# A change to a kernel

A Trainium2 kernel in raw Bass. Each change is traced through the code before it is run; then its result is given, and at the end why.

## The inputs

From the reference program:

~~~python
D_MODEL = 1024
BATCH = 1
SEQ = 256
DEPTH = 2
DEC_BATCH = 1
DEC_SEQ = 64
PAST_LEN = 512
CHUNK = 64
N_EVEN = (DEPTH + 1) // 2
N_ODD = DEPTH // 2
EPS = 1e-6
A_HEADS = 8
A_HEAD_DIM = 64
A_W = A_HEADS * A_HEAD_DIM
IDX_HEADS = 4
IDX_DIM = 64
TOPK_MAX = 256
Q_BLOCK = 64
N_BUCKETS = 32
MAX_DISTANCE = 128
B_HEADS = 4
B_KEY_DIM = 64
B_VAL_DIM = 128
B_KW = B_HEADS * B_KEY_DIM
B_VW = B_HEADS * B_VAL_DIM
B_GATE_RANK = 16
B_GATE_TAU = 16.0
C_HEADS = 8
C_HEAD_DIM = 128
C_W = C_HEADS * C_HEAD_DIM
CONV_WIDTH = 4
CONV_CH = 3 * C_W
D_FF = 2816
EVEN_SIZES = (A_W, A_W, A_W, IDX_HEADS * IDX_DIM, IDX_DIM, IDX_HEADS, B_KW, B_KW, B_VW, B_VW, B_GATE_RANK)
EVEN_IN = 3 * A_W + IDX_HEADS * IDX_DIM + IDX_DIM + IDX_HEADS + 2 * B_KW + 2 * B_VW + B_GATE_RANK
ODD_SIZES = (CONV_CH, C_W, C_HEADS, C_HEADS)
ODD_IN = CONV_CH + C_W + 2 * C_HEADS
kernel_name = 'streaming_dsa_gla_gdn_macaron_step'
~~~

The reference program's inputs, by name, type and shape:

~~~text
x_prompt: float32 [1, 256, 1024]
x_sample: float32 [1, 64, 1024]
cache_attn_k: float32 [1, 1, 512, 8, 64]
cache_attn_v: float32 [1, 1, 512, 8, 64]
cache_idx_k: float32 [1, 1, 512, 64]
state_gla: float32 [1, 1, 4, 64, 128]
state_delta: float32 [1, 1, 8, 128, 128]
state_conv: float32 [1, 1, 3, 3072]
ffn_norm: float32 [2, 2, 1024]
ffn_w_gate: float32 [2, 2, 1024, 2816]
ffn_w_up: float32 [2, 2, 1024, 2816]
ffn_w_down: float32 [2, 2, 2816, 1024]
mix_norm: float32 [2, 1024]
ev_w_in: float32 [1, 1024, 3412]
ev_q_norm: float32 [1, 64]
ev_k_norm: float32 [1, 64]
rel_bias: float32 [32, 8]
ev_gate_w2: float32 [1, 16, 256]
ev_gate_b2: float32 [1, 256]
ev_gla_norm: float32 [1, 128]
ev_w_out: float32 [1, 1024, 1024]
od_w_in: float32 [1, 1024, 4112]
od_conv_w: float32 [1, 4, 3072]
od_a_log: float32 [1, 8]
od_dt_bias: float32 [1, 8]
od_norm: float32 [1, 128]
od_w_out: float32 [1, 1024, 1024]
~~~

## The kernel

This version passes the check below. Parts that the changes do not touch are left out, as marked.

~~~python
from contextlib import ExitStack
import concourse.bass as bass
from concourse import mybir
ALU = mybir.AluOpType
ACT = mybir.ActivationFunctionType
F32 = mybir.dt.float32
F32R = mybir.dt.float32r
AX = mybir.AxisListType.X
P = 128
D = 1024
KT = D // P
TP, TS = 256, 64
T = TP + TS
ARENA_N = 52968
RB_N = 29300
CH = 64
NCH = T // CH
PAST = 512
FF = 2816
FT = FF // P
# ... lines 21 to 26 left out
IDX_H, IDX_D, IDX_PAIRS = 4, 64, 2
# ... lines 28 to 31 left out
C_H, C_D, C_PAIRS = 8, 128, 4
N_BUCKETS, MAX_DIST = 32, 128
REL0 = NK_S - 1
REL_N = 640
EV = {}
# ... lines 37 to 41 left out
EV_LOADS = [[(EV["qi"], 128), (EV["qi"] + 128, 128)], [(EV["ki"], 68), (EV["ab"], 16)]]
# ... lines 43 to 46 left out
N_EV = 2 * len(EV_LOADS)
OD_TILES = list(range(8, 16)) + list(range(0, 8)) + list(range(16, 32))
N_OD = len(OD_TILES)
GU_FFN = [0, 22 + 14, 22 + 14 + 22, 22 + 14 + 22 + 22 + 16]
GU_EV = 22
GU_OD = 80
# ... lines 53 to 57 left out
def bucket_runs():
    def bucket(rel):
        n, half = abs(rel), N_BUCKETS // 2
# ... lines 61 to 73 left out
def build(nc, I, O):
    with ExitStack() as ctx:
        def sb(name, shape):
            return ctx.enter_context(nc.sbuf_tensor(name, shape, F32))
        def sem(name):
            return ctx.enter_context(nc.semaphore(name))
# ... lines 80 to 83 left out
        def place(name, *dims):
            at = placed[0]
            n_ = 1
            for d in dims:
                n_ *= d
            placed[0] = at + (n_ + 7) // 8 * 8
            assert placed[0] <= ARENA_N
            return nc.alloc_sbuf_tensor_at(name, [P, *dims], F32, offset=arena_at + 4 * at), at
        def rounded(name, at, *dims):
            return nc.alloc_sbuf_tensor_at(name, [P, *dims], F32R, offset=arena_at + 4 * at)
# ... lines 94 to 100 stand in the diff
        ones, _ = place("ones", P)
        cols, _ = place("cols", 226)
        rs, _ = place("rs", 1280)
        oT = hT[:, :, :]
        h_hi = rounded("h_hi", hT_at, KT, T)
# ... lines 106 to 111 stand in the diff
        def banks(b, m, n):
            return PS[:, b * 512:(b + m) * 512].rearrange("p (a c) -> p a c", a=m)[:, :, 0:n]
        def view(t, at, *dims):
            n = 1
            for d in dims:
                n *= d
            flat = t[:, at:at + n]
            if len(dims) == 1:
                return flat
            names = "abcd"[:len(dims)]
            return flat.rearrange(f"p ({' '.join(names)}) -> p {' '.join(names)}",
                                  **{n_: d for n_, d in zip(names, dims)})
# ... lines 124 to 126 left out
        qbd = view(RA, 0, NCH, A_PAIRS, P)
        qibd = view(RA, 2560, NCH, IDX_PAIRS, P)
        pT = view(RA, 3840, 5, 512)
# ... lines 130 to 135 stand in the diff
        e_b = view(RA, 3840 + 1920, 2, T)
        dwi = view(RA, 6400, 10, CH)
        n = SPLIT_N
        rstd = view(RB, n, T); n += T
# ... lines 140 to 160 left out
        bd_at = n
# ... lines 162 to 165 left out
        kwtok = view(RB, n, 3, 68); n += 204
# ... lines 167 to 170 left out
        qm = view(RB, n, B_PAIRS, T); n += 640
# ... lines 172 to 177 stand in the diff
        ktok = view(RB, 0, 3, 512)
        rX3 = view(RB, l_at, 2, 256)
        rX2 = view(RB, l_at + 512, 2, 192)
        rYS = view(RB, l_at + 896, 2, NK_S)
        rY1 = view(RB, l_at + 2048, 2, 128)
# ... lines 183 to 190 left out
        Dm = view(RB, n, NCH, C_PAIRS, P); n += 2560
# ... lines 192 to 198 stand in the diff
        colG = view(RB, n, 2, NCH, C_PAIRS); n += 40
# ... lines 200 to 221 left out
        Rr = view(RA, 6144, C_PAIRS, P)
        S_odd = view(RA, 0, C_H, P)
        S_sample = view(RA, 1024, C_H, P)
# ... lines 225 to 232 stand in the diff
        gated = view(rs, 640, 2, T)
# ... lines 234 to 241 left out
        def growv(i):
            return rows8[:, i, :]
# ... lines 244 to 247 left out
        C_FFN, C_MIX, C_GLA, C_OD, C_B2, C_QN, C_KN = 0, 32, 48, 49, 50, 52, 53
        C_CONV, C_ST = 54, 150
        gu_loaded = [sem("gu_loaded0"), sem("gu_loaded1")]
        dn_loaded = [sem("dn_loaded0"), sem("dn_loaded1")]
        gu_half, gu_done = sem("gu_half"), sem("gu_done")
        dn_half, dn_done = sem("dn_half"), sem("dn_done")
# ... lines 254 to 260 stand in the diff
        params_in, x_in, caches_in, small_in, out_sem = (sem(s) for s in (
            "params_in", "x_in", "caches_in", "small_in", "out_sem"))
        pool_step, dve_step, act_step = sem("pool_step"), sem("dve_step"), sem("act_step")
        pro_pe, pro_evac = sem("pro_pe"), sem("pro_evac")
        scratch = nc.dram_tensor("bias_rows", (A_H, CH, REL_N), F32, kind="Internal").ap()
        def gu_source(n):
# ... lines 267 to 273 left out
            if GU_EV <= n < GU_EV + len(EV_LOADS):
                tiles = EV_LOADS[n - GU_EV]
# ... lines 276 to 297 left out
        def halves_before(f, c):
            return 2 * ((FT + KT) * f + c)
        def gu_free(n):
# ... lines 301 to 307 stand in the diff
                    return lo_done, halves_before(f, FT + n - DN_FFN[f] + 1)
            return dn_done, n + 1
        X_FFN = [0, 16, 24, 40]
# ... lines 311 to 321 stand in the diff
                 "vt_evac t1 u1_pe u1_evac bm y_pe y_evac t_pe u_pe t_upd u_upd cs_pe cs_evac eg qe ks_pe r_ready "
                 "vn_pe vn_evac o_pe s_pe s_upd osq osum orecip orstd osp zt og states ds_in gexp spread")
        o = {k: sem("od_" + k) for k in names.split()}
        block = ctx.enter_context(nc.Block())
        @block.sync
        def _(sp):
            def load_gu(n):
                if n >= 2:
                    sp.wait_ge(*gu_free(n - 2))
                for dst, src in gu_source(n):
                    sp.dma_start(dst, src).then_inc(gu_loaded[n % 2], 16)
# ... lines 333 to 360 left out
            sp.dma_start(kcn, I["cache_attn_k"][0, 0].rearrange("(t p) h d -> p t (h d)", p=P)).then_inc(caches_in, 16)
            sp.dma_start(vcache, I["cache_attn_v"][0, 0].rearrange("(t p) h d -> p t (h d)", p=P)).then_inc(caches_in, 16)
            sp.dma_start(ipn, I["cache_idx_k"][0, 0].rearrange("(t p) d -> p t d", p=P)).then_inc(caches_in, 16)
            sp.dma_start(Sg5,
                         I["state_gla"][0, 0].rearrange("(a b) d e -> a (b d) e", b=2).rearrange("a q e -> q a e")).then_inc(caches_in, 16)
            sp.dma_start(w2[0:B_RANK, :], I["ev_gate_w2"][0]).then_inc(caches_in, 16)
# ... lines 367 to 391 stand in the diff
        @block.tensor
        def _(pe):
            mm, tr = pe.matmul, pe.transpose
# ... lines 395 to 408 left out
            def norm(r):
                if r == 0:
                    pe.wait_ge(pro_evac, 7)
                    for k in range(KT):
                        if k % 2 == 0:
                            pe.wait_ge(sq_done, k // 2 + 1)
                        ins = mm(bank(6, T), ones[:, :], squares[:, k, :], start=(k == 0), stop=(k == KT - 1))
                else:
                    pe.wait_ge(total_ready, r)
                    ins = mm(bank(6, T), ones[:, :], total, start=True, stop=True)
                ins.then_inc(norm_sum, 1)
            def block_product(out, slot, at, hi, lo, first, last):
                w_hi, w_lo = w_parts[:, slot, 0, at:at + P], w_parts[:, slot, 1, at:at + P]
# ... lines 422 to 456 left out
            def project_out(base_dn, base_x):
                for m in range(KT):
# ... lines 459 to 461 left out
                    pe.wait_ge(x_upd, base_x + 1 + m)
                    for k in range(KT):
# ... lines 464 to 478 stand in the diff
                pe.wait_ge(caches_in, 16 * 5)
                for p in range(A_PAIRS):
                    for kt in range(4):
                        ins = tr(bank(p)[:, kt * P:(kt + 1) * P], kcn[:, kt, p * P:(p + 1) * P], ident[:, :])
                    ins.then_inc(s["kct_pe"], 1)
                for kt in range(4):
# ... lines 485 to 494 stand in the diff
                        raw_scores_x()
# ... lines 496 to 498 left out
                        raw_scores_y()
# ... lines 500 to 506 stand in the diff
                        gate()
# ... lines 508 to 511 left out
                pe.wait_ge(s["pv_evac"], 5)
                project_out(DN_EV, X_EV)
            def key_token_rows():
                pe.wait_ge(s["ev_evac"], T_KI + 1)
# ... lines 516 to 518 left out
                ins.then_inc(s["kw_pe"], 1)
            def raw_scores_x():
                pe.wait_ge(s["idx_prep"], 1)
                for b, bk in ((3, 4), (2, 5)):
# ... lines 523 to 552 stand in the diff
                    pe.wait_ge(squared, p + 1)
                    ins = mm(bank(4 + p, T), halves[:, :], sqE[:, p, :], start=True, stop=True)
                ins.then_inc(done, 1)
            def gate():
                pe.wait_ge(s["qk_recip"], 2)
                for j in range(2):
                    ins = mm(bank(4 + j, T), w2[0:B_RANK, j * P:(j + 1) * P], pr[0:B_RANK, T_AB, :], start=True, stop=True)
                ins.then_inc(s["gate_pe"], 1)
# ... lines 561 to 606 left out
            def attention():
# ... lines 608 to 669 left out
                scores(4)
# ... lines 671 to 685 stand in the diff
                        gate_rows(0)
# ... lines 687 to 699 left out
                value_rows((4,))
# ... lines 701 to 706 stand in the diff
                    for c in range(NCH):
                        at = (w * NCH + c) * 8
                        ins = tr(bank(6)[0:CH, at:at + 8], growv(2 + w)[0:C_H, c * CH:(c + 1) * CH], ident[0:C_H, 0:C_H])
# ... lines 710 to 821 left out
            def recurrence():
# ... lines 823 to 866 left out
                for t in range(24):
                    if t == 0:
                        pe.wait_ge(o["s_upd"], NCH)
                    b, at = (t // 4, t % 4) if t < 16 else (6 + (t - 16) // 4, t % 4)
# ... lines 871 to 894 left out
        def _(sc):
            act_ = sc.activation
            steps = [0]
            def link(ins):
                steps[0] += 1
                ins.then_inc(act_step, 1)
                sc.wait_ge(act_step, steps[0])
            def copy(out, in_, scale=1.0):
                return act_(out, in_, ACT.Copy, scale=scale)
# ... lines 904 to 930 left out
            def split_gate_up(f, slot, c, i):
# ... lines 932 to 945 left out
                for j in range(2):
                    copy(w_parts[:, slot, 0, j * 1024:(j + 1) * 1024], gu[:, slot, j * 1024:(j + 1) * 1024])\
                        .then_inc(hi_done, 1)
            def split_down(f, slot, m, i):
# ... lines 950 to 953 left out
                else:
                    sc.wait_ge(gu_done, GU_FFN[f] + FT - 1 + m)
# ... lines 956 to 961 stand in the diff
                    act_(tanh_g[:, slot, :], gated[:, slot, :], ACT.Tanh, scale=0.5).then_inc(tanh_done, 1)
                if f == 0:
                    sc.wait_ge(pro_evac, 7)
                    for j in range(4):
                        act_(squares[:, 2 * j:2 * j + 2, :], xT[:, 2 * j:2 * j + 2, :], ACT.Square).then_inc(sq_done, 1)
                sc.wait_ge(x_upd, x_base + 2)
                for k in range(KT):
                    copy(h_hi[:, k, :], xT[:, k, :], cols[:, gain + k:gain + k + 1]).then_inc(h_hi_done, 1)
# ... lines 970 to 982 left out
                    split_down(f, 1, 1, i)
# ... lines 984 to 989 stand in the diff
                sc.wait_ge(s["kct_pe"], 5)
# ... lines 991 to 999 stand in the diff
                            copy(dst, bank(t % 4, T).rearrange("p (c t) -> p c t", t=CH)).then_inc(s["ev_evac"], 1)
# ... lines 1001 to 1020 stand in the diff
                            act_(sqE[:, p, :], pr[:, T_K + p, :], ACT.Square).then_inc(s["ksq"], 1)
                        sc.wait_ge(s["qk_recip"], 1)
                        act_(rs[:, 0:4 * T], rs[:, 0:4 * T], ACT.Sqrt).then_inc(s["qk_rstd"], 1)
                    if l == 11:
                        sc.wait_ge(s["qk_recip"], 2)
                        act_(rs[:, 0:4 * T], rs[:, 0:4 * T], ACT.Sqrt).then_inc(s["qk_rstd"], 1)
                sc.wait_ge(s["g_neg"], 1)
# ... lines 1028 to 1079 left out
                turned(3)
                exps(4)
# ... lines 1082 to 1087 stand in the diff
                        if t >= 4:
                            sc.wait_ge(o["conv"], t - 3)
                        copy(qp[:, t % 4, 3:259], bank(t % 4, TP))
                        copy(qp[:, t % 4, 262:326], bank(t % 4)[:, TP:T]).then_inc(o["evac"], 1)
                    else:
                        copy(zT[:, t - 24, :], bank(t % 4, T)).then_inc(o["evac"], 1)
                def silu_tanh(t):
# ... lines 1095 to 1097 left out
                    act_(th2[:, t % 2, :], cring[:, t % 4, :], ACT.Tanh, scale=0.5).then_inc(o["th"], 1)
                def square(g):
# ... lines 1100 to 1102 left out
                    act_(sq4, group(g), ACT.Square).then_inc(o["sq"], 1)
# ... lines 1104 to 1117 stand in the diff
                        sc.wait_ge(o["cols_ready"], 1)
                        act_(egc, colG[:, 0, :, :], ACT.Exp).then_inc(o["gexp"], 1)
                    if t in (6, 8):
                        half = t // 2 - 3
                        sc.wait_ge(o["row_pe"], half + 1)
                        act_(expG[:, 4 * half:4 * half + 4, :], banks(4, 4, T), ACT.Exp).then_inc(o["eg"], 1)
# ... lines 1124 to 1190 left out
            def epilogue():
                for i in range(3):
                    n_ = P if i < 2 else TS
                    for half in range(2):
                        sc.wait_ge(pro_pe, 7 + 2 * i + half + 1)
# ... lines 1196 to 1200 left out
            even()
# ... lines 1202 to 1208 stand in the diff
            epilogue()
        @block.vector
        def _(ve):
            tt, ts, stt, cp = ve.tensor_tensor, ve.tensor_scalar, ve.scalar_tensor_tensor, ve.tensor_copy
            steps = [0]
            def link(ins):
                steps[0] += 1
                ins.then_inc(dve_step, 1)
                ve.wait_ge(dve_step, steps[0])
            def mean_square_recip(r):
                ve.wait_ge(norm_sum, r + 1)
# ... lines 1220 to 1230 stand in the diff
                    w = slice(j * raw.shape[2] // 2, (j + 1) * raw.shape[2] // 2)
                    ve.wait_ge(hi_done, halves_before(f, c) + 1 + j + 4 * i)
                    tt(w_parts[:, slot, 1, w], half, w_parts[:, slot, 0, w].bitcast(F32), ALU.subtract).then_inc(lo_done, 1)
            def ffn(f, gain):
                act_hi_32 = act_hi[:, :].bitcast(F32)
                mids = (2 * FT + KT) * f
                def activate(slot, c, i):
# ... lines 1238 to 1249 left out
                    cp(act_hi[:, cols_], gated[:, slot, :]).then_inc(act_mid, 1)
                    ve.wait_ge(act_mid, mids + 2 + 2 * c + 4 * i)
                    tt(act_lo[:, cols_], gated[:, slot, :], act_hi_32[:, cols_], ALU.subtract).then_inc(act_split, 1)
                def residual(slot, m, i):
                    ve.wait_ge(dn_done, DN_FFN[f] + 1 + m + 2 * i)
                    tt(tanh_g[:, slot, :], bank(4 + slot, T), rstd, ALU.mult).then_inc(act_mid, 1)
                    ve.wait_ge(act_mid, mids + 2 * FT + 1 + m + 2 * i)
                    xm = xf[:, m * T:(m + 1) * T] if type(i) is int else xf[:, bass.ds(2 * T * i + T * m, T)]
# ... lines 1258 to 1264 stand in the diff
                mean_square_recip(NORM_FFN[f])
                activate(0, 0, 0)
                with ve.Fori(0, FT // 2 - 1) as i:
# ... lines 1268 to 1283 left out
            def residual(base_dn):
                for m in range(KT):
                    ve.wait_ge((dn_half, dn_done)[m % 2], half_count(base_dn, m))
                    tt(xT[:, m, :], bank(4 + m % 2, T), xT[:, m, :], ALU.add).then_inc(x_upd, 1)
            def half_count(base_dn, m):
                if m % 2:
# ... lines 1290 to 1298 stand in the diff
                for par in range(2):
                    h = slice(par * IDX_D, (par + 1) * IDX_D)
# ... lines 1301 to 1303 left out
                ins.then_inc(s["idx_prep"], 1)
                ve.wait_ge(s["kw_pe"], 1)
# ... lines 1306 to 1315 left out
                tt(dwi, istk.unsqueeze(1).to_broadcast([P, 10, CH]),
                   wcol.rearrange("p c a -> p (c a)").unsqueeze(2).to_broadcast([P, 10, CH]), ALU.mult)\
                    .then_inc(s["dwi_ready"], 1)
# ... lines 1319 to 1322 left out
                def penalty(pen, work):
                    ts(pen[0:CH, :], work, TAKEN, -BIG, ALU.not_equal, ALU.mult)
# ... lines 1325 to 1342 stand in the diff
                    ve.wait_ge(summed, 1)
                    link(ts(view(rs, 0, 4, T), banks(4, 4, T), 1.0 / A_D, EPS, ALU.mult, ALU.add))
                    ve.reciprocal(rs[:, 0:4 * T], rs[:, 0:4 * T]).then_inc(s["qk_recip"], 1)
                left = TOP_S // 8 - TOP_P // 8
# ... lines 1347 to 1353 stand in the diff
                        ins = stt(qbd[h, :, p, par * CH:(par + 1) * CH],
                                  pr[h, T_Q + p, :].rearrange("p (c t) -> p c t", t=CH), cols[h, C_QN:C_QN + 1],
                                  rs[h, p * T:(p + 1) * T].rearrange("p (c t) -> p c t", t=CH), ALU.mult, ALU.mult)
                        ins.then_inc(s["q_ready"], 1)
                ve.wait_ge(s["q_ready"], 8)
# ... lines 1359 to 1379 left out
                tt(gdm.rearrange("p a (c t) -> p (a c) t", t=CH), g4, g4[:, :, CH // 2:CH // 2 + 1].to_broadcast([P, 10, CH]),
                   ALU.subtract)
# ... lines 1382 to 1388 stand in the diff
                    for p in range(B_PAIRS):
# ... lines 1390 to 1394 left out
                stt(qm, pr[:, T_QB:T_QB + 2, :], B_K ** -0.5, gdm, ALU.mult, ALU.mult).then_inc(s["bds_ready"], 1)
# ... lines 1396 to 1483 left out
            def odd():
                g = [growv(i)[0:C_H, :] for i in range(4)]
# ... lines 1486 to 1492 stand in the diff
                link(ts(g[3], g[3], 1.0, None, ALU.add))
# ... lines 1494 to 1500 left out
                def conv(t):
# ... lines 1502 to 1509 left out
                    for j in range(1, 4):
                        at = C_CONV + 24 * j + tile_
# ... lines 1512 to 1515 left out
                def silu(t):
                    ve.wait_ge(o["th"], t + 1)
                    part, h = OD_TILES[t] // 8, OD_TILES[t] % 8
# ... lines 1519 to 1660 left out
            ve.sem_inc(x_upd, 2)
            ve.sem_inc(act_done, 2)
            ve.sem_inc(act_split, 2)
            split(0, gu, 0, 0, 0)
            ffn(0, C_FFN)
# ... lines 1666 to 1672 stand in the diff
        def _(po):
            steps = [0]
            def link(ins):
                steps[0] += 1
                ins.then_inc(pool_step, 1)
                po.wait_ge(pool_step, steps[0])
            def store(dst, src):
                po.dma_start(dst, src).then_inc(out_sem, 16)
# ... lines 1681 to 1708 left out
            def squares_of(r, x_base):
                for k in range(KT):
                    po.wait_ge(x_upd, x_base - KT + k + 3)
# ... lines 1712 to 1714 left out
                    else:
                        ins = po.tensor_tensor(total, xT[:, k, :], xT[:, k, :], ALU.mult)
# ... lines 1717 to 1732 stand in the diff
                store(O[f"s_attn_{name}"][0, 0].rearrange("p h d -> p (h d)"), tok[0:TS, 2, :])
# ... lines 1734 to 1737 left out
            po.wait_ge(x_upd, X_FFN[1] + 2)
# ... lines 1739 to 1752 left out
            for i in range(6):
                m = 1 << i
                part = lev[:, i, :].rearrange("p (n r) -> p n r", r=2 * m)[:, :, 0:m]
# ... lines 1756 to 1761 left out
                    link(ins)
# ... lines 1763 to 1768 stand in the diff
                for c in range(NCH):
# ... lines 1770 to 1803 left out
    ins = {name: nc.dram_tensor(f"in_{name}", arrays[f"in_{name}"].shape, F32, kind="ExternalInput").ap()
           for name in INPUTS}
# ... lines 1806 to 1809 left out
~~~

## The check

Each version is built for the chip and then run in the instruction-level simulator with its race detector on. The run must end, and the outputs must be finite and agree with the reference within bounds. A version can fail by a data race, a semaphore race, a deadlock, NaN or inf, wrong values, a read of memory that it has not written, or a refusal by the build. The simulator fills memory that was never written with NaN and refuses most reads of bytes that still belong to an earlier tile.

## Change 1, to the kernel above

~~~diff
--- before.py
+++ after.py
@@ -94,7 +94,7 @@
         xT, _ = place("xT", KT, T)
         hT, hT_at = place("hT", KT, T)
         gu, _ = place("gu", 2, 2048)
-        dn, _ = place("dn", 2, FT * 128)
+        dn, dn_at = place("dn", 2, FT * 128)
         RA, RA_at = place("RA", 7040)
         RB, RB_at = place("RB", RB_N)
         ident, _ = place("ident", P)
@@ -106,6 +106,7 @@
         act_hi = rounded("act_hi", RA_at, FT * T)
         h_lo = rounded("h_lo", RB_at, KT, T)
         act_lo = rounded("act_lo", RB_at + KT * T, FT * T)
+        w_mix = rounded("w_mix", dn_at, 2, 2, KT * P)
         w_parts = rounded("w_parts", RB_at + (KT + FT) * T, 2, 2, FT * P)
         def bank(b, n=512, at=0):
             return PS[:, b * 512 + at:b * 512 + at + n]
@@ -130,6 +131,7 @@
         workX = view(RA, 3840, 256)
         workY = view(RA, 3840 + 256, 576)
         sqE = view(RA, 3840 + 1280, 4, T)
+        h32_even = view(RA, 3840, KT, T)
         gx = view(RA, 3840, 2, T)
         gx2 = view(RA, 3840 + 640, 2, T)
         e_mid_n = view(RA, 3840 + 1280, 2, T)
@@ -172,6 +174,7 @@
         pen3 = view(RB, n, 256); n += 256
         pen1 = view(RB, n, 128); n += 128
         assert n <= SPLIT_N, n
+        h_lo_even = rounded("h_lo_even", RB_at + bd_at, KT, T)
         vtok = view(RB, high_at + 2048, 3, 512)
         penS = view(RB, high_at + 2048 + 1536, NK_S)
         pen2 = view(RB, high_at + 2048 + 1536 + NK_S, 192)
@@ -192,7 +195,6 @@
         lev = view(RB, n, 6, P); n += 768
         maskI = view(RB, n, P); n += P
         maskS = view(RB, n, P); n += P
-        wab = view(RB, n, 8, 16); n += 128
         rows8 = view(RB, n, 4, T); n += 4 * T
         gl = view(RB, n, C_H, NCH); n += C_H * NCH
         es8 = view(RB, n, C_H, NCH); n += C_H * NCH
@@ -225,8 +227,11 @@
         sqO = view(RA, 2048, 512)
         zth = view(RA, 2560, 8, T)
         cring = view(RA, 0, 4, 323)
-        sq4 = view(RA, 2560, 4 * T)
-        th2 = view(RA, 3840, 2, 323)
+        sq4 = view(RA, 1292, 4 * T)
+        th2 = view(RA, 2572, 2, 323)
+        wab = view(RA, 3224, KT, 40)
+        h32_odd = view(RA, 0, KT, T)
+        h_lo_odd = rounded("h_lo_odd", RA_at + 4480, KT, T)
         vbx = pr[:, T_VB:T_VB + 4, :].rearrange("p a b -> p (a b)").rearrange("p (a c e) -> p a c e", a=2, e=P)
         ytok = view(RA, 0, 3, D)
         tanh_g = view(rs, 0, 2, T)
@@ -254,7 +259,8 @@
         x_upd = sem("x_upd")
         scaled, tanh_done, act_mid, act_done, act_split = (sem(s) for s in (
             "scaled", "tanh_done", "act_mid", "act_done", "act_split"))
-        hi_done, lo_done, h_hi_done = sem("hi_done"), sem("lo_done"), sem("h_hi_done")
+        hi_done, lo_done, h_hi_done, h_made = sem("hi_done"), sem("lo_done"), sem("h_hi_done"), sem("h_made")
+        mix_hi, mix_lo, mix_half = sem("mix_hi"), sem("mix_lo"), sem("mix_half")
         sq_done, total_ready, norm_sum, norm_recip, norm_rstd, h_ready = (sem(s) for s in (
             "sq_done", "total_ready", "norm_sum", "norm_recip", "norm_rstd", "h_ready"))
         consts = sem("consts")
@@ -301,7 +307,9 @@
             for f in range(4):
                 if GU_FFN[f] <= n < GU_FFN[f] + FT:
                     return lo_done, halves_before(f, n - GU_FFN[f] + 1)
-            return gu_done, n + 1
+            return mix_lo, mix_halves(n) + 4
+        def mix_halves(n):
+            return 4 * (n - GU_EV) if n < GU_OD else 2 * N_EV + 4 * (n - GU_OD)
         def dn_free(n):
             for f in range(4):
                 if DN_FFN[f] <= n < DN_FFN[f] + KT:
@@ -311,11 +319,11 @@
         X_EV, X_OD = 8, 32
         NORM_FFN = [0, 2, 3, 5]
         NORM_EV, NORM_OD = 1, 4
-        names = ("ev_evac kct_pe kct_evac kw_pe kw_evac idx_prep rawX rawX_used combX combX_used rawY rawY_used combY "
-                 "combY_used dwi_ready qsq ksq qsum ksum qk_recip qk_rstd q_ready k_ready gate_pe gate_used g_neg "
-                 "g_ln g_args g_exps bds_ready zero_q zero_bd ktr ktok_evac vtr vtok_evac ga_pe abd_ready vp_pe vp_evac "
+        names = ("ev_evac kct_pe kct_evac kw_pe kw_evac idx_prep raw raw_used comb "
+                 "comb_used dwi_ready qsq ksq qsum ksum qk_recip qk_rstd q_ready k_ready gate_pe gate_used g_neg "
+                 "g_ln g_args g_exps bds_ready zero ktr ktok_evac vtr vtok_evac ga_pe abd_ready vp_pe vp_evac "
                  "kl_pe kl_evac su_pe sg_ready go_pe go_evac gsq gsum grecip grstd sil_t ob_ready qk_pe l_done nmx "
-                 "exps_done p_ready pt_pe pt_evac pv_pe pv_evac bias_out bias_in zero_qi")
+                 "exps_done p_ready pt_pe pt_evac pv_pe pv_evac bias_out bias_in")
         s = {k: sem("ev_" + k) for k in names.split()}
         names = ("evac ab_in ab_pe conv th silu zero_v masks g1 g2 g_rows col_pe cols_ready row_pe "
                  "row_used dexp sq sum recip rstd kq_ready kk_pe kk_used kt_evac vt_pe "
@@ -367,25 +375,29 @@
             ffn(0, GU_EV)
             for l in range(2, len(EV_LOADS)):
                 load_gu(GU_EV + l)
+            load_gu(GU_FFN[1])
+            load_gu(GU_FFN[1] + 1)
+            sp.wait_ge(gu_done, GU_EV + len(EV_LOADS))
             load_dn(DN_EV)
             load_dn(DN_EV + 1)
-            load_gu(GU_FFN[1])
-            load_gu(GU_FFN[1] + 1)
             load_dn(DN_EV + 2)
             load_dn(DN_EV + 3)
             ffn(1, GU_FFN[2])
             sp.wait_ge(x_upd, X_FFN[1] + 2)
             sp.wait_ge(out_sem, 16 * 8)
-            sp.dma_start(wab, I["od_w_in"][0].rearrange("(k p) c -> p k c", p=P)[:, :, 4 * D:4 * D + 16])\
-              .then_inc(o["ab_in"], 16)
             sp.dma_start(Sd[:, 1, :, :], I["state_delta"][0, 0].rearrange("h d e -> d h e")).then_inc(o["ds_in"], 16)
             ffn(2, GU_OD)
+            sp.wait_ge(x_upd, X_OD + 2)
+            for at, c0, width in ((0, 4 * D, 16), (16, 4 * D, 16), (32, 4 * D + C_H, C_H)):
+                sp.dma_start(wab[:, :, at:at + width],
+                             I["od_w_in"][0].rearrange("(k p) c -> p k c", p=P)[:, :, c0:c0 + width]).then_inc(o["ab_in"], 16)
             for l in range(2, 16):
                 load_gu(GU_OD + l)
+            load_gu(GU_FFN[3])
+            load_gu(GU_FFN[3] + 1)
+            sp.wait_ge(gu_done, GU_OD + 16)
             load_dn(DN_OD)
             load_dn(DN_OD + 1)
-            load_gu(GU_FFN[3])
-            load_gu(GU_FFN[3] + 1)
             load_dn(DN_OD + 2)
             load_dn(DN_OD + 3)
             ffn(3, None)
@@ -464,15 +476,22 @@
                         ins = mm(bank(4 + m % 2, T), dn[:, n % 2, k * 256 + (m % 2) * P:k * 256 + (m % 2) * P + P],
                                  oT[:, k, :], start=(k == 0), stop=(k == KT - 1))
                     ins.then_inc((dn_half, dn_done)[m % 2], 1)
-            def project_in(n, t, widths, evac):
-                pe.wait_ge(gu_loaded[n % 2], 32 * (n // 2 + 1))
+            def project_in(n, t, h_lo_, evac):
                 for j in range(2):
                     if t + j >= 4:
                         pe.wait_ge(evac, t + j - 3)
                     for k in range(KT):
-                        ins = mm(bank((t + j) % 4, T)[0:widths[j], :],
-                                 gu[:, n % 2, k * 256 + j * P:k * 256 + j * P + widths[j]], hT[:, k, :],
-                                 start=(k == 0), stop=(k == KT - 1))
+                        if k % 4 == 0:
+                            pe.wait_ge(mix_lo, mix_halves(n) + 2 * j + k // 4 + 1)
+                        if t + j == 0:
+                            pe.wait_ge(h_ready, KT * (NORM_EV if n < GU_OD else NORM_OD) + k + 1)
+                        w_hi, w_lo = (w_mix[:, j, part, k * P:(k + 1) * P] for part in range(2))
+                        out = bank((t + j) % 4, T)
+                        mm(out, w_hi, h_hi[:, k, :], start=(k == 0), stop=False)
+                        mm(out, w_hi, h_lo_[:, k, :], start=False, stop=False)
+                        ins = mm(out, w_lo, h_hi[:, k, :], start=False, stop=(k == KT - 1))
+                        if k == 3:
+                            ins.then_inc(mix_half, 1)
                     ins.then_inc((gu_half, gu_done)[j], 1)
             def even():
                 pe.wait_ge(x_upd, X_EV + 2)
@@ -485,10 +504,9 @@
                     ins = tr(bank(7)[0:IDX_D, kt * P:(kt + 1) * P], ipn[:, kt, :], ident[:, :])
                 ins.then_inc(s["kct_pe"], 1)
                 norm(NORM_EV)
-                pe.wait_ge(h_ready, KT * (NORM_EV + 1))
                 pe.wait_ge(s["kct_evac"], 5)
-                for l, tiles in enumerate(EV_LOADS):
-                    project_in(GU_EV + l, 2 * l, [w for _, w in tiles], s["ev_evac"])
+                for l in range(len(EV_LOADS)):
+                    project_in(GU_EV + l, 2 * l, h_lo_even, s["ev_evac"])
                     if l == 2:
                         key_token_rows()
                     if l == 4:
@@ -500,7 +518,7 @@
                     if l == 7:
                         combine_y()
                     if l == 8:
-                        head_sums(s["qsq"], s["combY_used"], 1, s["qsum"])
+                        head_sums(s["qsq"], s["comb_used"], 2, s["qsum"])
                     if l == 9:
                         head_sums(s["ksq"], s["qk_recip"], 1, s["ksum"])
                     if l == 10:
@@ -523,30 +541,30 @@
                     for p in range(IDX_PAIRS):
                         ins = mm(bank(bk)[:, p * 256:p * 256 + CH * (b + 1)], qibd[:, b, p, :], kiT[:, 0:CH * (b + 1)],
                                  start=True, stop=True)
-                ins.then_inc(s["rawX"], 1)
+                ins.then_inc(s["raw"], 1)
             def weigh(b, out, rrow, done=None):
                 for p in range(IDX_PAIRS):
                     ins = mm(out, dwi[:, 2 * b + p, :], rrow(p), start=(p == 0), stop=(p == 1))
                 if done is not None:
                     ins.then_inc(done, 1)
             def combine_x():
-                pe.wait_ge(s["rawX_used"], 1)
+                pe.wait_ge(s["raw_used"], 1)
                 pe.wait_ge(s["dwi_ready"], 1)
                 weigh(3, bank(7)[CH:P, 0:256], lambda p: rX3[:, p, :])
-                weigh(2, bank(7)[0:CH, 0:192], lambda p: rX2[:, p, :], s["combX"])
+                weigh(2, bank(7)[0:CH, 0:192], lambda p: rX2[:, p, :], s["comb"])
             def raw_scores_y():
                 for p in range(IDX_PAIRS):
                     mm(bank(4)[:, p * 128:(p + 1) * 128], qibd[:, 1, p, :], kiT[:, 0:128], start=True, stop=True)
                     mm(bank(5 + p), qibd[:, 4, p, :], kiT[:, TP:TP + 512], start=True, stop=True)
                     ins = mm(bank(4)[:, 256 + 64 * p:320 + 64 * p], qibd[:, 4, p, :], kiT[:, TP + 512:TP + NK_S],
                              start=True, stop=True)
-                ins.then_inc(s["rawY"], 1)
+                ins.then_inc(s["raw"], 1)
             def combine_y():
-                pe.wait_ge(s["rawY_used"], 1)
-                pe.wait_ge(s["combX_used"], 1)
+                pe.wait_ge(s["raw_used"], 2)
+                pe.wait_ge(s["comb_used"], 1)
                 weigh(4, bank(7)[CH:P, :], lambda p: rYS[:, p, 0:512])
                 weigh(4, bank(4)[CH:P, 0:64], lambda p: rYS[:, p, 512:NK_S])
-                weigh(1, bank(4)[0:CH, 128:256], lambda p: rY1[:, p, :], s["combY"])
+                weigh(1, bank(4)[0:CH, 128:256], lambda p: rY1[:, p, :], s["comb"])
             def head_sums(squared, free, n_free, done):
                 pe.wait_ge(free, n_free)
                 for p in range(4):
@@ -671,15 +689,10 @@
                 turn(4)
                 values(4)
             def odd():
-                pe.wait_ge(h_ready, KT * (NORM_OD + 1))
-                pe.wait_ge(o["ab_in"], 16)
-                for j in range(2):
-                    for k in range(KT):
-                        ins = mm(bank(4 + j, T)[0:C_H, :], wab[:, k, 8 * j:8 * j + 8], hT[:, k, :],
-                                 start=(k == 0), stop=(k == KT - 1))
-                ins.then_inc(o["ab_pe"], 1)
                 for l in range(16):
-                    project_in(GU_OD + l, 2 * l, [P, P], o["evac"])
+                    project_in(GU_OD + l, 2 * l, h_lo_odd, o["evac"])
+                    if l == 0:
+                        gates()
                     if l == 1:
                         gate_columns()
                     if l == 2:
@@ -701,6 +714,13 @@
                 recurrence()
                 pe.wait_ge(o["og"], NCH)
                 project_out(DN_OD, X_OD)
+            def gates():
+                pe.wait_ge(o["ab_in"], 48)
+                for k in range(KT):
+                    for part, h in ((0, h_hi), (1, h_lo_odd)):
+                        ins = mm(bank(4, T)[0:40, :], wab[:, k, :], h[:, k, :].bitcast(F32),
+                                 start=(k + part == 0), stop=(k == KT - 1 and part == 1))
+                ins.then_inc(o["ab_pe"], 1)
             def gate_columns():
                 pe.wait_ge(o["g_rows"], 1)
                 for w in range(2):
@@ -956,6 +976,23 @@
                 for j in range(2):
                     w = slice(j * FT * P // 2, (j + 1) * FT * P // 2)
                     copy(w_parts[:, slot, 0, w], dn[:, slot, w]).then_inc(hi_done, 1)
+            def split_mix(n, t):
+                j = t % 2
+                sc.wait_ge(gu_loaded[n % 2], 32 * (n // 2 + 1))
+                if t < 2:
+                    sc.wait_ge(lo_done, halves_before(1 if n < GU_OD else 3, 0))
+                raw = gu[:, n % 2, :].rearrange("p (k c) -> p k c", k=KT)[:, :, j * P:(j + 1) * P]
+                for half in range(2):
+                    if t >= 2 and half == 0:
+                        sc.wait_ge(mix_half, t - 1 + (0 if n < GU_OD else N_EV))
+                    elif t >= 2:
+                        sc.wait_ge((gu_half, gu_done)[j], n)
+                    copy(w_mix[:, j, 0, half * 512:(half + 1) * 512].rearrange("p (k c) -> p k c", k=4),
+                         raw[:, 4 * half:4 * half + 4, :]).then_inc(mix_hi, 1)
+            def h_high(r, h32):
+                for k in range(KT):
+                    sc.wait_ge(h_made, KT * (r // 3) + k + 1)
+                    copy(h_hi[:, k, :], h32[:, k, :]).then_inc(h_hi_done, 1)
             def ffn(f, gain, x_base):
                 def tanh(slot, c, i):
                     sc.wait_ge(scaled, FT * f + 1 + c + 2 * i)
@@ -984,6 +1021,8 @@
                 if f == 1:
                     split_gate_up(2, 0, 0, 0)
             def even():
+                split_mix(GU_EV, 0)
+                split_mix(GU_EV, 1)
                 for p in range(A_PAIRS):
                     sc.wait_ge(s["kct_pe"], p + 1)
                     copy(kcT[:, p, :], bank(p)).then_inc(s["kct_evac"], 1)
@@ -991,9 +1030,12 @@
                 copy(kiT[0:IDX_D, TP:TP + PAST], bank(7)[0:IDX_D, :])
                 copy(kiT[IDX_D:P, TP:TP + PAST], bank(7)[0:IDX_D, :]).then_inc(s["kct_evac"], 1)
                 root(NORM_EV)
+                h_high(NORM_EV, h32_even)
                 for l, tiles in enumerate(EV_LOADS):
                     for j, done in ((0, gu_half), (1, gu_done)):
                         t, w = 2 * l + j, tiles[j][1]
+                        if t + 2 < N_EV:
+                            split_mix(GU_EV + l + 1, t + 2)
                         sc.wait_ge(done, GU_EV + l + 1)
                         if T_VB <= t < T_VB + 4:
                             dst = vbx[:, (t - T_VB) // 2, :, (t % 2) * CH:(t % 2 + 1) * CH]
@@ -1001,20 +1043,20 @@
                         else:
                             copy(pr[0:w, t, :], bank(t % 4, T)[0:w, :]).then_inc(s["ev_evac"], 1)
                     if l == 4:
-                        sc.wait_ge(s["rawX"], 1)
+                        sc.wait_ge(s["raw"], 1)
                         act_(rX3, bank(4).rearrange("p (a c) -> p a c", a=2), ACT.Relu)
                         act_(rX2, bank(5).rearrange("p (a c) -> p a c", a=2)[:, :, 0:192], ACT.Relu)\
-                            .then_inc(s["rawX_used"], 1)
+                            .then_inc(s["raw_used"], 1)
                     if l == 5:
                         for p in range(4):
                             sc.wait_ge(s["ev_evac"], T_Q + p + 1)
                             act_(sqE[:, p, :], pr[:, T_Q + p, :], ACT.Square).then_inc(s["qsq"], 1)
                     if l == 6:
-                        sc.wait_ge(s["rawY"], 1)
+                        sc.wait_ge(s["raw"], 2)
                         for p in range(IDX_PAIRS):
                             act_(rYS[:, p, 0:512], bank(5 + p), ACT.Relu)
                             act_(rYS[:, p, 512:NK_S], bank(4)[:, 256 + 64 * p:320 + 64 * p], ACT.Relu)
-                        act_(rY1, bank(4, 256).rearrange("p (a c) -> p a c", a=2), ACT.Relu).then_inc(s["rawY_used"], 1)
+                        act_(rY1, bank(4, 256).rearrange("p (a c) -> p a c", a=2), ACT.Relu).then_inc(s["raw_used"], 1)
                     if l == 9:
                         sc.wait_ge(s["qsum"], 1)
                         for p in range(4):
@@ -1082,6 +1124,8 @@
                 turned(4)
             def odd():
                 def tile_out(t):
+                    if t + 2 < N_OD:
+                        split_mix(GU_OD + t // 2 + 1, t + 2)
                     done = (gu_half, gu_done)[t % 2]
                     sc.wait_ge(done, GU_OD + t // 2 + 1)
                     if t < 24:
@@ -1104,14 +1148,17 @@
                 def root(g):
                     sc.wait_ge(o["recip"], g + 1)
                     act_(hcol[:, g, :], hcol[:, g, :], ACT.Sqrt).then_inc(o["rstd"], 1)
-                sc.wait_ge(small_in, 48)
-                act_(cols[0:C_H, 224:225], cols[0:C_H, 222:223], ACT.Exp)
-                sc.wait_ge(o["g1"], 1)
-                act_(growv(3)[0:C_H, :], growv(3)[0:C_H, :], ACT.Exp)
-                link(act_(growv(1)[0:C_H, :], growv(1)[0:C_H, :], ACT.Exp))
-                act_(growv(1)[0:C_H, :], growv(1)[0:C_H, :], ACT.Ln, bias=1.0).then_inc(o["g2"], 1)
+                def gates():
+                    sc.wait_ge(small_in, 48)
+                    act_(cols[0:C_H, 224:225], cols[0:C_H, 222:223], ACT.Exp)
+                    sc.wait_ge(o["g1"], 1)
+                    act_(growv(3)[0:C_H, :], growv(3)[0:C_H, :], ACT.Exp)
+                    link(act_(growv(1)[0:C_H, :], growv(1)[0:C_H, :], ACT.Exp))
+                    act_(growv(1)[0:C_H, :], growv(1)[0:C_H, :], ACT.Ln, bias=1.0).then_inc(o["g2"], 1)
                 for t in range(N_OD):
                     tile_out(t)
+                    if t == 1:
+                        gates()
                     if t and t <= 24:
                         silu_tanh(t - 1)
                     if t == 3:
@@ -1202,7 +1249,10 @@
             split_gate_up(1, 0, 0, 0)
             ffn(1, C_FFN + 8, X_FFN[1])
             ffn(2, C_FFN + 16, X_FFN[2])
+            split_mix(GU_OD, 0)
+            split_mix(GU_OD, 1)
             root(NORM_OD)
+            h_high(NORM_OD, h32_odd)
             odd()
             split_gate_up(3, 0, 0, 0)
             ffn(3, C_FFN + 24, X_FFN[3])
@@ -1220,11 +1270,16 @@
                 link(ts(rstd, bank(6, T), 1.0 / D, EPS, ALU.mult, ALU.add))
                 ve.reciprocal(rstd, rstd).then_inc(norm_recip, 1)
                 ve.wait_ge(norm_rstd, r + 1)
-            def norm(r, gain):
+            def norm(r, gain, h32, h_lo_):
                 mean_square_recip(r)
-                for k in range(KT):
-                    stt(hT[:, k, :], xT[:, k, :], cols[:, gain + k:gain + k + 1], rstd, ALU.mult, ALU.mult)\
-                        .then_inc(h_ready, 1)
+                for k in range(KT + 1):
+                    if k < KT:
+                        stt(h32[:, k, :], xT[:, k, :], cols[:, gain + k:gain + k + 1], rstd, ALU.mult, ALU.mult)\
+                            .then_inc(h_made, 1)
+                    if k:
+                        ve.wait_ge(h_hi_done, KT * r + k)
+                        tt(h_lo_[:, k - 1, :], h32[:, k - 1, :], h_hi[:, k - 1, :].bitcast(F32), ALU.subtract)\
+                            .then_inc(h_ready, 1)
             def split(f, raw, slot, c, i):
                 for j in range(2):
                     half = raw[:, slot, j * raw.shape[2] // 2:(j + 1) * raw.shape[2] // 2]
@@ -1258,7 +1313,7 @@
                     stt(xm, tanh_g[:, slot, :], 0.25, xm, ALU.mult, ALU.add).then_inc(x_upd, 1)
                 xf = xT[:, :, :].rearrange("p k t -> p (k t)")
                 for k in range(KT):
-                    ve.wait_ge(h_hi_done, KT * f + k + 1)
+                    ve.wait_ge(h_hi_done, KT * NORM_FFN[f] + k + 1)
                     stt(h_lo[:, k, :], xT[:, k, :], cols[:, gain + k:gain + k + 1], h_hi[:, k, :].bitcast(F32),
                         ALU.mult, ALU.subtract).then_inc(h_ready, 1)
                 split(f, gu, 1, 1, 0)
@@ -1290,9 +1345,9 @@
                     return base_dn + m // 2 + 1
                 return (4 if base_dn == DN_OD else 0) + m // 2 + 1
             def even():
-                norm(1, C_MIX)
+                norm(NORM_EV, C_MIX, h32_even, h_lo_even)
                 ve.wait_ge(s["ev_evac"], 3)
-                ve.wait_ge(s["zero_qi"], 1)
+                ve.wait_ge(s["zero"], 1)
                 for h in (slice(0, IDX_D), slice(IDX_D, P)):
                     cp(kiT[h, 0:TP], pr[0:IDX_D, T_KI, 0:TP])
                     cp(kiT[h, TP + PAST:TP + NK_S], pr[0:IDX_D, T_KI, TP:T])
@@ -1325,18 +1380,18 @@
                     return ts(pen[CH:P, :], work, TAKEN, -BIG, ALU.not_equal, ALU.mult)
                 ve.memset(workX[0:CH, 192:256], PADDED)
                 ve.memset(workY[0:CH, 128:NK_S], PADDED)
-                ve.wait_ge(s["combX"], 1)
+                ve.wait_ge(s["comb"], 1)
                 cp(workX[CH:P, :], bank(7)[CH:P, 0:256])
-                cp(workX[0:CH, 0:192], bank(7)[0:CH, 0:192]).then_inc(s["combX_used"], 1)
-                ve.wait_ge(s["combX_used"], 1)
+                cp(workX[0:CH, 0:192], bank(7)[0:CH, 0:192]).then_inc(s["comb_used"], 1)
+                ve.wait_ge(s["comb_used"], 1)
                 take8(workX, TOP_P // 8)
                 penalty(pen3, workX[CH:P, :])
                 penalty(pen2, workX[0:CH, 0:192])
-                ve.wait_ge(s["combY"], 1)
+                ve.wait_ge(s["comb"], 2)
                 cp(workY[CH:P, 0:512], bank(7)[CH:P, :])
                 cp(workY[CH:P, 512:NK_S], bank(4)[CH:P, 0:64])
-                cp(workY[0:CH, 0:128], bank(4)[0:CH, 128:256]).then_inc(s["combY_used"], 1)
-                ve.wait_ge(s["combY_used"], 1)
+                cp(workY[0:CH, 0:128], bank(4)[0:CH, 128:256]).then_inc(s["comb_used"], 1)
+                ve.wait_ge(s["comb_used"], 2)
                 take8(workY, TOP_P // 8)
                 penalty(pen1, workY[0:CH, 0:128])
                 def head_rstd(summed, n_):
@@ -1347,7 +1402,7 @@
                 head_rstd(s["qsum"], 1)
                 take8(workY, left // 2)
                 ve.wait_ge(s["qk_rstd"], 1)
-                ve.wait_ge(s["zero_q"], 1)
+                ve.wait_ge(s["zero"], 2)
                 for p in range(A_PAIRS):
                     for par in range(2):
                         h = slice(par * A_D, (par + 1) * A_D)
@@ -1382,7 +1437,7 @@
                 tt(gdl.rearrange("p a (c t) -> p (a c) t", t=CH), g4[:, :, CH - 1:CH].to_broadcast([P, 10, CH]), g4,
                    ALU.subtract).then_inc(s["g_args"], 1)
                 ve.wait_ge(s["g_exps"], 1)
-                ve.wait_ge(s["zero_bd"], 1)
+                ve.wait_ge(s["zero"], 3)
                 for par in range(2):
                     h = slice(par * B_K, (par + 1) * B_K)
                     w = slice(par * CH, (par + 1) * CH)
@@ -1486,7 +1541,7 @@
                 link(ve.memset(qp[:, :, 0:3], 0.0))
                 ve.wait_ge(small_in, 48)
                 ve.wait_ge(o["ab_pe"], 1)
-                ts(g[3], bank(5, T)[0:C_H, :], -80.0, -1.0, ALU.max, ALU.mult)
+                ts(g[3], bank(4, T)[32:32 + C_H, :], -80.0, -1.0, ALU.max, ALU.mult)
                 link(ts(g[0], bank(4, T)[0:C_H, :], cols[0:C_H, 223:224], None, ALU.add))
                 stt(g[1], g[0], -1.0, g[0], ALU.mult, ALU.min).then_inc(o["g1"], 1)
                 ve.wait_ge(o["g2"], 1)
@@ -1666,7 +1721,7 @@
             even()
             ffn(1, C_FFN + 8)
             ffn(2, C_FFN + 16)
-            norm(NORM_OD, C_MIX + 8)
+            norm(NORM_OD, C_MIX + 8, h32_odd, h_lo_odd)
             odd()
             ffn(3, C_FFN + 24)
         @block.gpsimd
@@ -1717,16 +1772,28 @@
                     if k < KT - 1:
                         link(ins)
                 ins.then_inc(total_ready, 1)
+            def split_mix(n, t):
+                j = t % 2
+                raw = gu[:, n % 2, :].rearrange("p (k c) -> p k c", k=KT)[:, :, j * P:(j + 1) * P]
+                for half in range(2):
+                    w = slice(half * 512, (half + 1) * 512)
+                    po.wait_ge(mix_hi, mix_halves(n) + 2 * j + half + 1)
+                    po.tensor_tensor(w_mix[:, j, 1, w].rearrange("p (k c) -> p k c", k=4),
+                                     raw[:, 4 * half:4 * half + 4, :],
+                                     w_mix[:, j, 0, w].bitcast(F32).rearrange("p (k c) -> p k c", k=4),
+                                     ALU.subtract).then_inc(mix_lo, 1)
             squares_of(NORM_EV, X_EV)
-            po.wait_ge(x_upd, X_EV + 2)
-            po.wait_ge(h_ready, KT * (NORM_EV + 1))
-            po.memset(view(RA, 2560, 1280), 0.0).then_inc(s["zero_qi"], 1)
-            po.memset(view(RA, 0, 2560), 0.0).then_inc(s["zero_q"], 1)
-            po.wait_ge(s["kct_pe"], 4)
-            po.memset(view(RB, bd_at, 3840), 0.0).then_inc(s["zero_bd"], 1)
-            po.wait_ge(s["kw_evac"], 1)
-            store(O["p_idx_k"][0, 0].rearrange("(i p) d -> p i d", p=P), kwtok[:, 0:2, 0:IDX_D])
-            store(O["s_idx_k"][0, 0], kwtok[0:TS, 2, 0:IDX_D])
+            for t in range(N_EV):
+                split_mix(GU_EV + t // 2, t)
+                if t == 1:
+                    po.memset(view(RA, 2560, 1280), 0.0).then_inc(s["zero"], 1)
+                    po.memset(view(RA, 0, 2560), 0.0).then_inc(s["zero"], 1)
+                if t == 12:
+                    po.wait_ge(s["kw_evac"], 1)
+                    store(O["p_idx_k"][0, 0].rearrange("(i p) d -> p i d", p=P), kwtok[:, 0:2, 0:IDX_D])
+                    store(O["s_idx_k"][0, 0], kwtok[0:TS, 2, 0:IDX_D])
+            po.wait_ge(gu_done, GU_EV + len(EV_LOADS))
+            po.memset(view(RB, bd_at, 3840), 0.0).then_inc(s["zero"], 1)
             for name, tok in (("v", vtok), ("k", ktok)):
                 po.wait_ge(s[name + "tok_evac"], 3)
                 store(O[f"p_attn_{name}"][0, 0].rearrange("(i p) h d -> p i (h d)", p=P), tok[:, 0:2, :])
@@ -1763,6 +1830,9 @@
             ins.then_inc(o["masks"], 1)
             squares_of(NORM_FFN[2], X_FFN[2])
             squares_of(NORM_OD, X_OD)
+            for t in range(N_OD):
+                split_mix(GU_OD + t // 2, t)
+            po.wait_ge(gu_done, GU_OD + 16)
             po.memset(vnew.rearrange("p a b e -> p (a b e)"), 0.0).then_inc(o["zero_v"], 1)
             po.sem_inc(o["states"], 1)
             for level in range(5):
~~~

### Trace

1. Hunks in order.
- `dn_at` is kept, and `w_mix` (F32R, 2×2×1024) is laid over `dn`.
- `h32_even` takes RA 3840..6400, `h_lo_even` takes RB from `bd_at`, and `wab` leaves RB.
- RA for the odd block: `sq4` 1292..2572, `th2` 2572..3218, `wab` 3224..3544, `h32_odd` 0..2560, `h_lo_odd` 4480..7040.
- New semaphores are `h_made`, `mix_hi`, `mix_lo`, `mix_half`. `gu_free` now uses `mix_lo`.
- raw, comb and zero semaphores are merged.
- SP delays the `dn` loads behind `gu_done` and loads `wab` in three DMAs after `X_OD + 2`.
- PE: split `project_in`, plus `gates()` on bank 4.
- ACT: `split_mix`, `h_high`, deferred `gates()`.
- DVE: `norm` makes h32 and h_lo, and gate rows are read from partitions 32..39.
- Pool: `split_mix`, with memsets and stores moved.

2. Space. `w_mix` needs 4096 words and `dn` has 2·22·128 = 5632. `h_lo_odd` ends at 4480 + 2560 = 7040, exactly RA's size. `th2` ends at 2572 + 646 = 3218, below 3224. Nothing is out of bounds, and dropping `wab` only lowers later RB offsets by 128.

3. Does the first `w_mix` write hit a live `dn`? ACT waits `lo_done, halves_before(1, 0)` = 2·30 = 60. Each of the 22 + 8 splits of ffn 0 adds 2, so at 60 both ACT's and DVE's reads of `dn` are finished. For the odd block, `halves_before(3, 0)` = 180 says the same of ffn 2. At the other end SP waits `gu_done` 22 + 14 = 36, or 80 + 16 = 96, before `load_dn`. PE's last `w_mix` read raises that count, and Pool and ACT precede it through `mix_lo` and `mix_hi`.

4. Ring counts. Tile t = 2 waits `mix_half` ≥ 1, which is tile 0's k == 3. Its second half waits `gu_half` ≥ 23, where n = 23 and load 22 has finished. Tile 27 waits `mix_half` ≥ 26, meaning tile 25, and `gu_done` ≥ 35. In the odd block t = 2 waits 1 + 28 = 29, the first odd tile. PE waits `mix_halves(n) + 2j + k//4 + 1`: for n = 22 that is 1, 2, 3, 4, and for n = 80 it starts at 56 + 1, with 14·4 = 56 already posted. The counts agree.

5. gu refill. SP's load n + 2 waits `mix_lo` ≥ `mix_halves(n) + 4`, after Pool's reads of load n. Pool's reads follow ACT's by `mix_hi`. ACT waits `gu_loaded` 32·(n//2 + 1) before the reads, and the refill of that slot comes only afterwards, so two loads cannot share the count.

6. Narrow tiles: load 1 carries widths 68 and 16, yet `split_mix` copies all 128 columns. Is anything unwritten read? ffn 0 copies `gu[:, slot, j * 1024:(j + 1) * 1024]` for both halves, so the slot was filled before. The remainder is stale and finite, and evacuation takes only `bank(t % 4, T)[0:w, :]`.

7. Norm handshake. r = 1: `h_made` ≥ k + 1, `h_hi_done` ≥ 8 + k, `h_ready` ≥ 8 + k + 1. r = 4: `h_made` ≥ 8 + k + 1, `h_hi_done` ≥ 32 + k. ffn 1 (r = 2) waits 16 + k + 1, after ffn 0's 8 and the even block's 8. DVE never waits on an item it has not yet released, since `h_made` k goes out before the wait for k − 1.

8. Early Pool memsets. RA 0..3840 is cleared at t == 1 without the old `h_ready` wait. Could PE still be reading `act_hi`? `squares_of(NORM_EV, X_EV)` precedes it and ends on `x_upd` ≥ 8 − 8 + 7 + 3 = 10, so every ffn 0 residual, hence every down product, is over. `h32_even` starts at 3840, outside the memset.

9. `h_lo_even` lies in the 3840 words of `view(RB, bd_at, 3840)`. The old version zeroed these after `h_ready` and `kct_pe`, and kept them for the block diagonals. DVE writes h_lo after `norm_sum`, which PE issues after the cache transposes. The memset now waits `gu_done` 36, after PE's last h_lo read, and DVE waits `zero` ≥ 3. What shares the words before the norm is left out.

10. Merged semaphores: raw (PE 1, 2), raw_used (ACT), comb (PE), comb_used (DVE), zero (Pool 1, 2, 3). Each has one incrementing engine in program order, so a wait cannot be met by another's increment. `head_sums` now waits `comb_used` 2, the same event as before.

11. Even-block progress. ACT at l == 4 waits `raw`; tiles 10 and 11 are already split, and PE reaches `raw_scores_x` without later tiles. Pool at t == 12 waits `kw_evac`, which rests on PE's l == 2 work and DVE, behind tiles 0..5 only. No cycle shows.

12. Gates. Stationary columns 0..15 and 16..31 are the same 16 source columns; 32..39 are source columns 4D + 8..4D + 15. Hence partitions 0..7 hold the first gate, and `bank(4, T)[32:32 + C_H, :]` the second, at a quadrant start. Three DMAs give 48, matching `ab_in, 48`. Both operands are F32 by the bitcast. SP loads `wab` after `x_upd` 34, when `act_hi` is dead. PE runs `gates()` after l == 0, whose tiles are pre-split, and ACT waits for g1 only after tile 1. This closes.

13. Odd RA reuse. DVE's `conv` writes `cring` only after all eight `h_hi_done`, so ACT has left `h32_odd`. `sq4` and `th2` follow conv and silu. `zth` (2560..5120) and `Rr` (6144..6656) overlap `h_lo_odd`. `Rr` takes the name of the recurrence's right-hand side, and `recurrence()` comes after the loop. The lines writing `zth` are left out.

14. Pool in the odd block now finishes 32 splits and waits `gu_done` 96 before zeroing `vnew` and the level loop. Does PE, DVE or ACT need a level result inside the projection loop? That would be a cycle. `recurrence()` and `value_rows((4,))` are placed after the loop, but lines 687 to 699 are left out, so no printed wait shows the cycle. The added wait is the one needed if `vnew` shares words with h_lo.

15. Weighing. No printed line yields a fault. The riskiest access is `w_mix` over `dn`, closed by `sc.wait_ge(lo_done, halves_before(1 if n < GU_OD else 3, 0))` and `sp.wait_ge(gu_done, GU_EV + len(EV_LOADS))`. The residual risks are a hang through Pool's late level loop, then an unseen RA overlap. The forecast is a pass.

Verdict before the run: it passes the check (chance of passing: 69 in 100).

### Result

The version passed the check.

## Why change 1 passed

A near version failed with a data race:

~~~text
RaceCondition: Single-core race (core 0)
READ(w_mix_63) without proper synchronization with prior op WRITE(dn_52) that updates dn_loaded0 to 80, but this READ only waited on dn_loaded0 >= 64. The prior op is SDMA packets on HWDGE queue of SP (qSPDynamicHW) engines 0,1,2,3,4,5,6,7,8,9,10,11,12,13,14,15 (#87 on engine 0).
Prior Instruction I-176 :  SP DMACopy wait:S[lo_done]>=58 out=[dt.float32@dn_52_set:[[5632, 128], [256, 8], [1, 256]]] in=[dt.float32@in_ev_w_out_set:[[1024, 128], [131072, 8], [1, 256]]] queue=qSPDynamicHW mode=Copy oob_is_err=True cce_op=AluOpType.bypass single_packet=False ant_dge_precooked=True  update:S[dn_loaded0]+=16
[cut]
~~~

From that version to this one:

~~~diff
--- before.py
+++ after.py
@@ -376,8 +376,9 @@
             for l in range(2, len(EV_LOADS)):
                 load_gu(GU_EV + l)
+            load_gu(GU_FFN[1])
+            load_gu(GU_FFN[1] + 1)
+            sp.wait_ge(gu_done, GU_EV + len(EV_LOADS))
             load_dn(DN_EV)
             load_dn(DN_EV + 1)
-            load_gu(GU_FFN[1])
-            load_gu(GU_FFN[1] + 1)
             load_dn(DN_EV + 2)
             load_dn(DN_EV + 3)
@@ -388,14 +389,14 @@
             ffn(2, GU_OD)
             sp.wait_ge(x_upd, X_OD + 2)
-            for j in range(2):
-                c0 = 4 * D + C_H * j
-                sp.dma_start(wab[:, :, 32 * j:32 * j + C_H],
-                             I["od_w_in"][0].rearrange("(k p) c -> p k c", p=P)[:, :, c0:c0 + C_H]).then_inc(o["ab_in"], 16)
+            for at, c0, width in ((0, 4 * D, 16), (16, 4 * D, 16), (32, 4 * D + C_H, C_H)):
+                sp.dma_start(wab[:, :, at:at + width],
+                             I["od_w_in"][0].rearrange("(k p) c -> p k c", p=P)[:, :, c0:c0 + width]).then_inc(o["ab_in"], 16)
             for l in range(2, 16):
                 load_gu(GU_OD + l)
+            load_gu(GU_FFN[3])
+            load_gu(GU_FFN[3] + 1)
+            sp.wait_ge(gu_done, GU_OD + 16)
             load_dn(DN_OD)
             load_dn(DN_OD + 1)
-            load_gu(GU_FFN[3])
-            load_gu(GU_FFN[3] + 1)
             load_dn(DN_OD + 2)
             load_dn(DN_OD + 3)
@@ -715,5 +716,5 @@
                 project_out(DN_OD, X_OD)
             def gates():
-                pe.wait_ge(o["ab_in"], 32)
+                pe.wait_ge(o["ab_in"], 48)
                 for k in range(KT):
                     for part, h in ((0, h_hi), (1, h_lo_odd)):
~~~

The easiest place to break is `w_mix`, laid over `dn` at `dn_at`: it takes 4096 of the 5632 words, all of slot 0 and 1280 words of slot 1. Two waits hold it. ACT enters after `sc.wait_ge(lo_done, halves_before(1 if n < GU_OD else 3, 0))`, 60 or 180, when the raw `dn` of every earlier FFN has been split. SP refills only after `sp.wait_ge(gu_done, GU_EV + len(EV_LOADS))`, 36, which PE posts on the last even projection matmul.

The near version lacked that second wait. Its I-176 waited only `S[lo_done]>=58`, which shows that ffn 0 had split its last slot 0 tile and says nothing of `w_mix`. SP got there after `load_gu(35)`, that is `mix_lo` at 48: 24 of 28 tiles split, the last ones still to come. The DMA wrote 8×256 = 2048 words per partition, exactly `w_mix[:, 0]`. The read had waited `dn_loaded0 >= 64`, before this load's 80. The part of the message shown does not name the reading engine. The `wab` lines of the second diff, which also fill columns 8 to 31, lie in RA and have no part in this race.

The rule comes from the code and the message: when two names share bytes, a DMA refill must be ordered after the last engine read under the newer name. A DMA landing there would corrupt weights on a chip too. The odd block's `sp.wait_ge(gu_done, GU_OD + 16)`, 96, guards the same overlay; the near version lacked it too, but the message shown concerns only the even block's load.

The trace in hindsight. The forecast was right. Step 3 decided it: it asked about both ends of the overlay and gave 60, 180, 36 and 96, which recount correctly; step 15 then named the same two lines as the riskiest access. No step's conclusion is false, but step 4 overstates one count: `gu_half` at 23 is posted by the first tile of load 22 alone, so load 22 need not have finished; that tile is all that the reuse of `w_mix[:, 0]` needs. Step 13 left `zth` to unseen lines and read the use of `Rr` from its name. Steps 9 and 14 rest partly on left-out lines: what else shares the words at `bd_at`, and whether a level result is wanted inside the projection loop. The passing run settles these doubts for the simulator: no race on `zth`, `Rr` or the `bd_at` words was reported, and Pool's later level loop causes no hang.

To carry over. When a buffer is laid over another that DMAs refill, check that each refill waits for the last reader under the new name, since the old free-slot count only covers readers under the old one.
